# A change to a kernel

A Trainium2 kernel in raw Bass. Each change is traced through the code before it is run; then its result is given, and at the end why.

## The inputs

From the reference program:

~~~python
D_MODEL = 1024
BATCH = 1
SEQ = 512
DEPTH = 2
EPS = 1e-6
D_FF = 4 * D_MODEL
CONV_CH = D_MODEL // 2
CONV_WIDTH = 31
ATTN_HEAD_DIM = 64
ATTN_HEADS = (D_MODEL // 2) // ATTN_HEAD_DIM
ATTN_WIDTH = ATTN_HEADS * ATTN_HEAD_DIM
MOBA_BLOCK = 256
MOBA_TOP_K = 3
MOBA_Q_CHUNK = 32
AB_IN_WIDTH = 2 * CONV_CH + 3 * ATTN_WIDTH
AB_OUT_WIDTH = CONV_CH + ATTN_WIDTH
LRU_WIDTH = D_MODEL
LRU_HEADS = 8
LRU_BLOCK = LRU_WIDTH // LRU_HEADS
LRU_CONV_WIDTH = 4
LRU_C = 8.0
N_EVEN = (DEPTH + 1) // 2
N_ODD = DEPTH // 2
CHUNK = 64
N_META = 16
ROPE_THETA = 10000.0
A_HEADS = 4
A_DK = 128
A_DV = 128
A_CONV = 4
B_HEADS = 4
B_DH = 128
IDX_HEADS = 8
IDX_DIM = 64
TOPK_MAX = 256
TOPK_DIV = 4
Q_BLOCK = 64
D_FF_2 = 2816
FFN_CONV = 3
A_WIDTH = A_HEADS * A_DV
B_WIDTH = B_HEADS * B_DH
IN_SPLITS = (A_HEADS * A_DK, A_HEADS * A_DK, A_WIDTH, A_WIDTH, A_HEADS, A_HEADS,
             B_WIDTH, B_DH, B_DH, IDX_HEADS * IDX_DIM, IDX_DIM, IDX_HEADS)
IN_COLS = sum(IN_SPLITS)
def setup_inputs(seed=0):
    out = dict(first_inputs(seed))
    for name, value in second_inputs(seed + 1).items():
        if name != "x":
            out[name + "_2"] = value
    return out
def setup_inputs(seed=0):
    import zlib
    import numpy as np
    out = dict(_drawn_inputs(seed))
    spreads = {}
    factors = {'ab_ln_g': 3.021,
     'ab_ln_b': 5.101,
     'c_b_r': 8.0,
     'c_b_i': 8.0,
     'a_out_norm_2': 5.944,
     'q_norm_2': 8.0,
     'k_norm_2': 8.0,
     'kidx_norm_2': 5.868,
     'norm_ffn_2': 2.877}
    for name, (base, spread) in spreads.items():
        noise = np.random.default_rng([zlib.crc32(name.encode()), seed]).standard_normal(out[name].shape)
        drawn = base * np.exp(spread * noise) if base else spread * noise
        out[name] = __import__('jax').numpy.asarray(drawn.astype(out[name].dtype))
    for name, factor in factors.items():
        out[name] = (out[name] * factor).astype(out[name].dtype)
    return out
~~~

## The kernel

This version passes the check below. Parts that the changes do not touch are left out, as marked.

~~~python
import math
import concourse.bass as bass
from concourse import mybir
F32 = mybir.dt.float32
F32R = mybir.dt.float32r
ALU = mybir.AluOpType
ACT = mybir.ActivationFunctionType
AX = mybir.AxisListType
P = 128
D = 1024
KT = D // P
SEQ = 512
# ... lines 13 to 20 left out
DH = 64
# ... lines 22 to 96 left out
        for pair in range(4):
# ... lines 98 to 174 left out
    def made(self, sem):
        self.seen[sem.name] = self.seen.get(sem.name, 0) + 1
        self.latest = (sem, self.seen[sem.name])
        return 1
    def mine(self):
        return self.latest
    def next(self, sem, n=1):
# ... lines 182 to 194 left out
NARROW_AT = P - 64 - 8
# ... lines 196 to 201 left out
CONST1 = [("ident", P), ("ones", P)]
# ... lines 203 to 214 left out
def build(nc, stream, xt, vec1, vec2, const1, const2, dist, lru_w, meta, saved_x, out):
# ... lines 216 to 235 left out
    ident = c1[:, C1["ident"][0]:C1["ident"][1]]
# ... lines 237 to 258 left out
    qs = m0.take("queries", [P, 4, SEQ])
    places.append(m0.at)
    ks = m0.take("keys", [P, 4, SEQ])
# ... lines 262 to 268 left out
    vt = m0.take("values_by_token", [P, 4, SEQ])
    bias = m0.take("alibi", [P, 2, SEQ])
    sm = m0.take("softmax", [P, 4, SEQ])
    pt = m0.take("probs_t", [P, 2, 2, SEQ])
    small = m0.take("row_values", [P, 4, 8])
# ... lines 274 to 334 left out
    dt = [four(ub[:, 0, :]), four(ub[:, 1, :])]
    lt, solved, turned, products = small_tiles(ik[:, :]), small_tiles(rt[:, :]), small_tiles(ub[:, 1, :]), small_tiles(bv[:, :])
    gates = [ub[:, 0, :], ub[:, 1, :], sb_[:, 0, :], sb_[:, 1, :]]
    saved_gates = nc.dram_tensor("saved_gates", (KT * P, T), F32, kind="Internal").ap()
    scratch = nc.dram_tensor("unit_scratch", (4 * KIND_PITCH,), F32, kind="Internal")
    def by_token(kind, u):
        return bass.AP(scratch, kind * KIND_PITCH + u * UNIT_PITCH, [[P, P], [HEAD_PITCH, A_HEADS], [1, P]])
    def small_blocks(kind, u):
        n, step = (P, 1) if u else (A_HEADS, P // SMALL)
        return bass.AP(scratch, kind * KIND_PITCH + u * UNIT_PITCH, [[step * BLOCK_PITCH, n], [P, SMALL], [1, SMALL]])
    oh = Area(nc, A + 2 * TILES4, end).take("out_hi", [P, KT, T], F32R)
    ol = Area(nc, W, end).take("out_lo", [P, KT, T], F32R)
    yh = Area(nc, A, end).take("mixed_hi", [P, KT, T], F32R)
    yl = Area(nc, W + 2 * TILES4, end).take("mixed_lo", [P, KT, T], F32R)
    acc = nc.alloc_psum_tensor("acc", [P, 4, 512], F32)
    aux = nc.alloc_psum_tensor("aux", [P, 4, 512], F32)
    def sem(name):
        return nc.alloc_semaphore(name)
    landed = [sem(f"w_landed_{n}") for n in range(RAW_SLOTS)]
    loaded, dist_landed = sem("tables_landed"), sem("distance_landed")
    x_landed = [sem(f"x_landed_{k}") for k in range(KT)]
    lru_landed = sem("lru_weights_landed")
    stored = sem("output_stored")
    w_hi, w_lo, w_used = sem("w_hi_ready"), sem("w_lo_ready"), sem("w_piece_used")
    taken = sem("acc_taken")
    act_seq, dve_seq = sem("act_steps"), sem("dve_steps")
    sq_ready, sq_added, ss_full, root_ready = sem("square_ready"), sem("square_added"), sem("square_sum_full"), sem("root_ready")
    n_hi, n_ready = sem("n_hi_ready"), sem("n_ready")
    h_sq, h_hi, h_ready = sem("hidden_ready"), sem("hidden_hi_ready"), sem("hidden_lo_ready")
    sig_ready = sem("sigmoid_ready")
    pad_clear = sem("pads_clear")
    conv_ready = sem("conv_ready")
# ... lines 367 to 374 stand in the diff
    gelu_ready = sem("gelu_ready")
    xc_gated, x_final = sem("lru_input_gated"), sem("x_final")
    a_ready, m_ready, mult_ready, yc_ready = sem("lru_decay"), sem("lru_square"), sem("lru_mult"), sem("lru_out")
    rate_in, rate_ready = sem("lru_rate_exp"), sem("lru_rate_ready")
    scale_ready, rates_full = sem("norm_scale_ready"), sem("rates_full")
    dsq_ready, dsq_used, dsum_full = sem("head_square_ready"), sem("head_square_used"), sem("head_sums_full")
    droot_ready, gained = sem("head_roots_ready"), sem("gained")
    rot_full, rope_done = sem("turned_full"), sem("rope_done")
    is_full, irelu, iscore = sem("index_logits_full"), sem("index_relu"), sem("index_added")
    vtok_full, vtok_ready = sem("v_tokens_full"), sem("v_tokens_ready")
    bs_full, bshift, bexp, bp_ready = sem("dsa_scores_full"), sem("dsa_shifted"), sem("dsa_exp"), sem("dsa_probs")
    bt_full, bt_ready, bo_full, bo_ready = sem("dsa_turned"), sem("dsa_probs_t"), sem("dsa_out_full"), sem("dsa_out_taken")
    csig, silu_in, silu_out = sem("silu_sigmoid"), sem("silu_in"), sem("silu_out")
    abe_in, abe_out = sem("rates_in"), sem("rates_exp")
    g_in, gcol_full = sem("decay_logs"), sem("decay_sums")
    norms_turned = sem("norms_turned")
    out_sq, out_var, out_root = sem("out_squares_ready"), sem("out_mean_ready"), sem("out_root_ready")
    ot_ready, out_turned = sem("out_by_token_ready"), sem("out_turned")
    ugb_full, udt, udt_exp, ukq_full = sem("row_values_full"), sem("decay_diff"), sem("decay_exp"), sem("products_full")
    egr_ready, unit_made = sem("exp_g_row_ready"), sem("unit_staged")
    scratch_zero, scratch_clear = sem("scratch_zero_ready"), sem("scratch_clear")
    unit_sent = [sem(f"unit_sent_{n}") for n in range(2)]
    blocks_landed = sem("blocks_landed")
    blocks_solved, solved_sent = sem("blocks_solved"), sem("solved_sent")
    mxy_landed = [sem(f"unit_blocks_landed_{n}") for n in range(2)]
    qkt_landed = [sem(f"qk_t_landed_{n}") for n in range(2)]
    utok_full, utok_ready, vb_ready = sem("tokens_full"), sem("tokens_scaled"), sem("v_tokens_copied")
    uct_ready, up1_full, up1_ready = sem("join_block_ready"), sem("join_half_full"), sem("join_half_ready")
    ux_full, ux_ready, uy_full, uy_ready = sem("join_full"), sem("join_ready"), sem("last_join_full"), sem("last_join_ready")
    uw_full, uw_ready = sem("w_full"), sem("w_ready")
    uv_full, uv_ready, uso_full, us_ready, uo_done = sem("v_new_full"), sem("v_new_ready"), sem("step_full"), sem("state_ready"), sem("step_out_taken")
    oz_ready, o_hi, o_ready = sem("out_gated"), sem("out_hi_ready"), sem("out_lo_ready")
# ... lines 407 to 508 left out
    def _(pe):
        c = Counts()
        at = {"piece": 0, "both": False, "block": 0, "evicted": 0}
        def product(job, hi, lo, cols, wait=None):
# ... lines 513 to 520 left out
            for b in range(n):
                if wait is not None:
                    pe.wait_ge(wait, c.next(wait))
                for i, (w, v) in enumerate(((wh, hi), (wh, lo), (wl, hi))):
                    for s in range(1 if one else 2):
                        o = acc[:, 2 * pair_of(job) if paired else bank_of(job), :] if one else \
                            acc[:, 2 * pair_of(job) + s, 0:HALF]
# ... lines 528 to 548 left out
        def fill_wide(blocks):
            for _ in range(blocks):
# ... lines 551 to 554 left out
                for i, (w, v) in enumerate(((wh, nh), (wh, nl), (wl, nh))):
                    mm = pe.matmul(acc[:, bank_of(p), :], w[:, p % W_SLOTS, P * b:P * b + P], v[:, b, ROW],
                                   start=(b == 0 and i == 0), stop=(b == KT - 1 and i == 2))
                at["block"] = (b + 1) % KT
                if b == KT - 1:
                    mm.then_inc(w_used, 1)
                    at["piece"] = p + 1
        def out_blocks(p, a, z, order, hi, lo):
            if a == 0:
                pe.wait_ge(w_lo, p + 1)
                pe.wait_ge(taken, p - 1 if shares(p) else p - 3)
            for n in range(a, z):
                b = order[n]
                pe.wait_ge(y_ready, c.at(y_ready) + n + 1)
                for i, (w, v) in enumerate(((wh, hi), (wh, lo), (wl, hi))):
                    mm = pe.matmul(acc[:, bank_of(p), :], w[:, p % W_SLOTS, P * b:P * b + P], v[b],
                                   start=(n == 0 and i == 0), stop=(n == KT - 1 and i == 2))
            if z == KT:
                mm.then_inc(w_used, 1)
                at["piece"] = p + 1
        def mixer0():
            pe.wait_ge(pad_clear, 1)
            for _ in range(6):
                pe.matmul(aux[:, 3, :], scale[:, 0:P], scale[:, 0:SEQ], start=True, stop=True)
            jobs(1, fresh=n_ready)
            for k in range(KT):
                pe.wait_ge(sq_ready, c.next(sq_ready))
                mm = pe.matmul(aux[:, 0, :], ones, first_squares[k], start=(k == 0), stop=(k == KT - 1))
            mm.then_inc(ss_full, 1)
            jobs(7)
            pe.wait_ge(root_ready, c.next(root_ready))
            jobs(FIRST_FILL - 8)
            def turn_v(pair):
                pe.wait_ge(taken, 11 + 3 * pair)
# ... lines 589 to 595 stand in the diff
            def scores(n):
                pair, i = divmod(n, 4)
                if n:
                    pe.wait_ge(s_shift, 2 * n)
                for hh in range(2):
                    half = slice(DH * hh, DH * hh + DH)
                    pe.matmul(aux[:, hh, 0:P * (i + 1)], qs[half, pair, P * i:P * i + P], ks[half, pair, 0:P * (i + 1)],
                              start=True, stop=True).then_inc(s_full, 1)
            def turn(n):
                pe.wait_ge(s_exp, 2 * n + 2)
                if n:
                    pe.wait_ge(pt_ready, n)
                else:
                    pe.wait_ge(conv_ready, 2)
                for hh in range(2):
                    for b in range(n % 4 + 1):
                        mm = pe.transpose(aux[:, 2 + hh, P * b:P * b + P], sm[:, 2 * (n % 2) + hh, P * b:P * b + P], ident)
                mm.then_inc(pt_full, 1)
            def values(n):
                pair, i = divmod(n, 4)
                pe.wait_ge(pt_ready, n + 1)
                if i == 0:
# ... lines 618 to 637 stand in the diff
            for n in range(ATTN_STEPS + 2):
                if n < ATTN_STEPS:
                    scores(n)
                fill_wide(PAIR_FILL[n] // 2)
                if 1 <= n < ATTN_STEPS + 1:
                    turn(n - 1)
                if n % 4 == 3 and n < 12:
                    turn_v(n // 4 + 1)
                fill_wide(PAIR_FILL[n] - PAIR_FILL[n] // 2)
                if n == 12:
                    pe.wait_ge(taken, FIRST_OUT)
                    pe.wait_ge(conv_ready, 4)
                    for i in range(4):
                        mm = pe.matmul(acc[:, 2, :], ones, cv[:, i, :], start=(i == 0), stop=(i == 3))
                    mm.then_inc(mean_full, 1)
                if n == 13:
                    for i in range(4):
# ... lines 655 to 662 stand in the diff
                    out(FIRST_OUT, 0, 2)
                if n == 15:
                    pe.wait_ge(ln_root, 1)
# ... lines 666 to 672 stand in the diff
            for p in (20, 21, 22):
                out(p, 7, 8)
            for p in range(23, 28):
                out(p, 0, 8)
            c.next(y_ready, KT)
        def mixer1():
            def gates_of(h):
                pe.wait_ge(xc_ready, h + 1)
                if h >= 2:
                    pe.wait_ge(ri_sig, h - 1)
                for g in range(2):
                    mm = pe.matmul(aux[:, 2 * (h % 2) + g, :], lw[:, LRU_HEADS * g + h, :], xc[:, h, :],
                                   start=True, stop=True)
                mm.then_inc(ri_full, 1)
            jobs(1, fresh=n_ready)
            square_sum(SEQ)
            jobs(2)
            pe.wait_ge(root_ready, c.next(root_ready))
            pe.wait_ge(lru_landed, 16)
            for h in range(KT):
                if h >= 2:
                    jobs(1)
                gates_of(h)
            jobs(KT - 1)
            first = at["piece"]
            for a, z in ((0, KT - 2), (KT - 2, KT)):
                for p in range(first, first + 3):
                    out_blocks(p, a, z, range(KT), y1_hi, y1_lo)
            for p in range(first + 3, first + KT):
                out_blocks(p, 0, KT, range(KT), y1_hi, y1_lo)
            c.next(y_ready, KT)
        def mlp1():
# ... lines 705 to 725 left out
        def narrow_product(half):
# ... lines 727 to 730 left out
            for i in range(KT // 2):
                b = KT // 2 * half + i
                pe.wait_ge(n_ready, c.next(n_ready))
                for k, (w, v) in enumerate(((wh, nh), (wh, nl), (wl, nh))):
                    for s in range(2):
                        at_ = 2 * P * i + NARROW_AT
                        mm = pe.matmul(acc[:, 2 * pair_of(p) + s, 0:HALF], w[:, p % W_SLOTS, at_:at_ + P],
# ... lines 738 to 741 left out
        def layer(l):
# ... lines 743 to 754 left out
            for u in range(UNITS):
                mm = pe.transpose(aux[:, 2, 16 * u:16 * u + 16], ub[64:80, 0, first(u):first(u) + P], ident[64:80, 64:80])
# ... lines 757 to 820 left out
            for u in range(UNITS):
                mm = pe.transpose(aux[:, 2, 16 * u:16 * u + 16], rt[0:16, first(u):first(u) + P], ident[0:16, 0:16])
# ... lines 823 to 825 left out
            for u in range(UNITS):
                mm = pe.transpose(aux[:, u // 4, P * (u % 4):P * (u % 4) + P], bv[:, first(u):first(u) + P], ident)
# ... lines 828 to 866 left out
        def branch(p, m, g):
# ... lines 868 to 870 left out
            banks = aux if m % 2 else acc
# ... lines 872 to 881 left out
        def fill(blocks):
# ... lines 883 to 889 left out
            for _ in range(blocks):
                b = at["block"]
                for i, (w, v) in enumerate(((wh, nh), (wh, nl), (wl, nh))):
                    for s in range(2):
                        mm = pe.matmul(acc[:, s, 0:HALF], w[:, p % W_SLOTS, P * b:P * b + P],
# ... lines 895 to 906 left out
        def prepare_keys(u):
# ... lines 908 to 910 left out
            heads(aux[:, 3, :], lambda o, h: mm_(o, gt[:, 1, 4 * u + h:4 * u + h + 1].to_broadcast([P, P]), const("until")))\
# ... lines 912 to 914 left out
            heads(acc[:, 3, :], lambda o, h: mm_(o, dk[:, h, cs], dk[:, h, cs]))
# ... lines 916 to 919 left out
        def tokens(u):
            cs = slice(first(u), first(u) + P)
            heads(aux[:, 0, :], lambda o, h: pe.transpose(o, dk[:, h, cs], ident))
            heads(aux[:, 2, :], lambda o, h: pe.transpose(o, dv[:, h, cs], ident)).then_inc(utok_full, 1)
        def join_half(u, n):
# ... lines 925 to 929 left out
            heads(aux[:, 0, :] if n else acc[:, 2 + (u - 1) % 2, :], lambda o, h: mm_(o, joins[n][:, h, :], mxy[:, u % 2, X_PART, h, :])).then_inc(up1_full, 1)
# ... lines 931 to 941 left out
        def w_and_u(u):
# ... lines 943 to 949 left out
            mm = heads(acc[:, 2 + u % 2, :], lambda o, h: pe.matmul(o, y_in[:, h, :], vb[:, h, :], start=h == 0, stop=True,
# ... lines 951 to 955 left out
        def step_v(v):
            pe.wait_ge(uw_ready, c.next(uw_ready))
            pe.wait_ge(us_ready, c.next(us_ready))
            for h in range(A_HEADS):
                mm = pe.matmul(acc[:, 2 + v % 2, P * h:P * h + P], nwt[:, h, :], states[v % 2][:, h, :],
# ... lines 961 to 977 left out
        def turn_out(v):
            n = P if v else META
            pe.wait_ge(ot_ready, c.next(ot_ready))
            for h in range(A_HEADS):
                mm = pe.transpose(aux[:, 3, P * h:P * h + n], ot[0:n, h, :], ident[0:n, 0:n])
# ... lines 983 to 1020 left out
        def attention():
# ... lines 1022 to 1031 left out
            for j in range(4):
# ... lines 1033 to 1037 left out
                for h in range(B_HEADS):
# ... lines 1039 to 1051 left out
                    if j == 0 and h == 1:
                        pe.wait_ge(bp_ready, c.next(bp_ready))
                        for g in range(B_HEADS):
                            mm = pe.transpose(aux[0:META, 2, META * g:META * g + META], meta_p[0:META, g, :],
                                              ident[0:META, 0:META])
                        mm.then_inc(bt_full, 1)
                    if j == 0 and h == 2:
                        pe.wait_ge(bt_ready, c.next(bt_ready))
                        pe.matmul(acc[:, 2, 0:4 * META], vtok[0:META, 0, :], sb_[0:META, 0, 0:4 * META],
# ... lines 1061 to 1066 left out
                for b in range(j + 3):
                    if b < j + 2:
# ... lines 1069 to 1071 left out
                        for h in range(B_HEADS):
                            mm = pe.transpose(aux[0:rows, TURN_BANKS[b % 2], P * h:P * h + P],
                                              pb[:, h, first(b):first(b) + rows], ident)
# ... lines 1075 to 1080 left out
                    mm = pe.matmul(acc[:, 2, :], vtok[0:rows, v, :], sb_[0:rows, (t + v) % 2, 0:512],
# ... lines 1082 to 1100 left out
    def _(act):
        c = Counts()
        at = {"piece": 0, "split": 0, "squared": False, "high": 0}
        def split(p):
            while at["split"] <= min(p, pieces - 1):
# ... lines 1106 to 1110 left out
                act.activation(wh[:, q % W_SLOTS, 0:n], raw[:, q % RAW_SLOTS, 0:n], ACT.Copy)\
# ... lines 1112 to 1122 left out
        def high(k, gains, s):
            act.activation(nh[:, k, s], x[:, k, s], ACT.Copy, scale=gains(k)).then_inc(n_hi, c.made(n_hi))
# ... lines 1125 to 1159 left out
        def high_twice(k):
            act.activation(nh[:, k, ROW], x[:, k, ROW], ACT.Copy, scale=two_gains[:, k:k + 1])\
                .then_inc(n_hi, c.made(n_hi))
        def last_jobs_twice():
            act.wait_ge(meta_gained, 2)
            act.activation(nh[:, :, 0:META], meta_n[:, :, :], ACT.Copy).then_inc(n_hi, c.made(n_hi))
# ... lines 1166 to 1188 left out
                act.activation(rt[:, :].rearrange("p (s t) -> p s t", s=2), aux[:, 0:2, 0:HALF], ACT.Sqrt,
                               scale=1.0 / D, bias=eps[:, 0:1]).then_inc(root_ready, c.made(root_ready))
        def first_norm():
            for k in range(KT):
                act.wait_ge(x_landed[k], 16)
                high(k, lambda k: vec("mix_norm", k), ROW)
                if k == 0:
                    split(0)
            split(1)
            for k in range(KT):
                act.activation(first_squares[k], x[:, k, ROW], ACT.Square).then_inc(sq_ready, c.made(sq_ready))
            split(AHEAD)
            root(SEQ)
        def mixer0():
            first_norm()
            for i in range(4):
                p = job()
                act.wait_ge(taken, p + 1)
                act.activation(sb_[:, i % 2, 0:SEQ], ub[:, i % 2, 0:SEQ], ACT.Sigmoid)\
                    .then_inc(sig_ready, c.made(sig_ready))
                job()
            def slopes(pair):
                for hh in range(2):
                    act.activation(bias[:, hh, :], distance, ACT.Copy, scale=-2.0 ** (-8.0 * (2 * pair + hh + 1) / HEADS))\
                        .then_inc(bias_ready, c.made(bias_ready))
            def copy_v(pair):
                act.wait_ge(vt_full, pair + 1)
                act.activation(vt[:, :, P * pair:P * pair + P], acc[:, 1, :].rearrange("p (a d) -> p a d", a=4),
                               ACT.Copy).then_inc(vt_copied, c.made(vt_copied))
            def copy_probs(n):
                act.wait_ge(pt_full, n + 1)
                if n >= 2:
# ... lines 1221 to 1229 stand in the diff
                job()
            act.wait_ge(dist_landed, 16)
            slopes(0)
            copy_v(0)
            for n in range(ATTN_STEPS + 2):
                pair, i = divmod(n, 4)
                if n < ATTN_STEPS:
                    w = P * (i + 1)
                    for hh in range(2):
                        t, b = sm[:, 2 * (n % 2) + hh, 0:w], 2 * (n % 2) + hh
                        act.wait_ge(s_shift, 2 * n + hh + 1)
                        act.activation(t, t, ACT.Exp, bias=small[:, 0, b:b + 1], scale=-1.0,
                                       accum_out=small[:, 1 + pair % 2, 2 * i + hh:2 * i + hh + 1])\
                            .then_inc(s_exp, c.made(s_exp))
                if i == 3 and pair < 3:
                    slopes(pair + 1)
                if 1 <= n < ATTN_STEPS + 1:
# ... lines 1247 to 1258 stand in the diff
                    for i in range(4):
                        act.wait_ge(cent_ready, c.next(cent_ready))
                        act.activation(zpad[:, i, 0:SEQ], cv[:, i, :], ACT.Square).then_inc(ln_sq, c.made(ln_sq))
                if n == 13:
                    act.wait_ge(var_full, 1)
# ... lines 1264 to 1270 stand in the diff
                        act.wait_ge(ln_scaled, c.next(ln_scaled))
                        act.activation(zpad[:, i, 0:SEQ], cv[:, i, :], ACT.Silu, scale=vec("ab_ln_g", i),
# ... lines 1273 to 1280 stand in the diff
            def gates_of(h):
                act.wait_ge(ri_full, c.next(ri_full))
                act.activation(rb[:, h, :], aux[:, 2 * (h % 2), :], ACT.Sigmoid, bias=vec("c_b_r", h))\
                    .then_inc(act_seq, c.made(act_seq))
                done = c.mine()
                if h >= 2:
                    act.wait_ge(xc_gated, h - 1)
                act.activation(sb_[:, h % 2, 0:SEQ], aux[:, 2 * (h % 2) + 1, :], ACT.Sigmoid, bias=vec("c_b_i", h))\
                    .then_inc(ri_sig, c.made(ri_sig))
                act.wait_ge(*done)
                act.activation(tb[:, h, :], rb[:, h, :], ACT.Tanh, scale=c8[:, 2, h:h + 1])\
                    .then_inc(tanh_ready, c.made(tanh_ready))
            def decay(h):
                if h >= 4:
                    act.wait_ge(m_ready, h - 3)
                act.activation(decay_squares[h % 4], rb[:, h, :], ACT.Exp, scale=c8[:, 4, h:h + 1])\
                    .then_inc(a_ready, c.made(a_ready))
                act.activation(rb[:, h, :], rb[:, h, :], ACT.Exp, scale=c8[:, 3, h:h + 1])\
                    .then_inc(a_ready, c.made(a_ready))
            def gelu(h):
                act.wait_ge(taken, first_gate + h + 1)
                act.activation(gb[:, h, :], gb[:, h, :], ACT.Gelu_apprx_tanh).then_inc(gelu_ready, c.made(gelu_ready))
            def high_of(h):
                act.wait_ge(yc_ready, h + 1)
                act.activation(y1_hi[h], xc[:, h, :], ACT.Copy).then_inc(y_hi, c.made(y_hi))
            job()
            job()
            act.wait_ge(rate_in, 2)
            for h in range(KT):
                job()
                gates_of(h)
# ... lines 1312 to 1344 left out
        def mlp1(layer):
            norm(lambda k: vec("mlp_norm", 8 * layer + k), SEQ)
            for what, q in mlp_order():
# ... lines 1348 to 1353 left out
                for m in range(KT):
# ... lines 1355 to 1359 left out
                    if what == "up":
                        act.wait_ge(h_sq, c.next(h_sq))
                        act.activation(hid_hi[:, q % 2, m, ROW], sb_[:, m % 2, 0:SEQ], ACT.Copy)\
                            .then_inc(h_hi, c.made(h_hi))
        def layer(l):
# ... lines 1365 to 1380 left out
            def gain(t, name):
                act.activation(t, t, ACT.Copy, scale=vec(name)).then_inc(gained, c.made(gained))
# ... lines 1383 to 1392 left out
            if l == 0:
                act.wait_ge(scratch_zero, 1)
                act.dma_start(bass.AP(scratch, X_PART * KIND_PITCH, [[P, P], [HEAD_PITCH, 2 * UNITS * A_HEADS], [1, P]]),
                              unit_out[:, 0, 0, 0:1, :].to_broadcast([P, 2 * UNITS * A_HEADS, P])).then_inc(scratch_clear, 16)
# ... lines 1397 to 1462 left out
            act.activation(vtok[:, 0:4, :], aux[:, 0, :].rearrange("p (u d) -> p u d", u=4), ACT.Copy)\
                .then_inc(act_seq, c.made(act_seq))
            act.activation(vtok[:, 4, :], aux[:, 1, 0:P], ACT.Copy).then_inc(vtok_ready, c.made(vtok_ready))
# ... lines 1466 to 1483 left out
            for h in range(4):
                act.activation(oh[:, 4 + h, :], ob[:, h, :], ACT.Copy).then_inc(o_hi, c.made(o_hi))
            for m in range(1, KEPT):
                job()
            for h in range(4):
                act.wait_ge(oz_ready, c.next(oz_ready))
                act.activation(oh[:, h, :], dq[:, h, :], ACT.Copy).then_inc(o_hi, c.made(o_hi))
            for m in range(4):
                second_gate(m)
            for m in range(KT):
                job()
                act.wait_ge(mix_ready, c.next(mix_ready))
                act.activation(yh[:, m, :], sqb[:, 0, :], ACT.Copy).then_inc(mix_hi, c.made(mix_hi))
# ... lines 1497 to 1500 left out
            for what, g in FFN_ORDER:
# ... lines 1502 to 1509 left out
                for i in range(a, b):
# ... lines 1511 to 1516 left out
                    act.activation(hid_hi[:, g % 2, i - a, kept], sb_[:, i % 2, kept], ACT.Copy).then_inc(h_hi, c.made(h_hi))
# ... lines 1518 to 1559 left out
        def slot(s, gate_tile):
# ... lines 1561 to 1565 left out
            def half(bank):
                act.wait_ge(up1_full, c.next(up1_full))
                act.activation(p1[:, :, :], by_head(bank), ACT.Copy).then_inc(up1_ready, c.made(up1_ready))
            def new_values(v):
                act.wait_ge(uv_full, c.next(uv_full))
                act.activation(vn[:, :, :], by_head(acc[:, 2 + v % 2, :]), ACT.Copy).then_inc(uv_ready, c.made(uv_ready))
# ... lines 1572 to 1577 left out
            if u < UNITS:
                act.wait_ge(utok_full, c.next(utok_full))
                for h in range(A_HEADS):
                    act.activation(vb[:, h, :], aux[:, 2, P * h:P * h + P], ACT.Copy, scale=norms[:, 0, u, 4 + h:5 + h])\
# ... lines 1582 to 1587 left out
            if joined:
                half(acc[:, 2 + v % 2, :])
# ... lines 1590 to 1612 left out
            if u < UNITS:
                if u:
                    act.wait_ge(uw_full, c.next(uw_full))
                    act.activation(nwt[:, :, :], by_head(aux[:, 0, :]), ACT.Copy, scale=-1.0)\
# ... lines 1617 to 1623 left out
        def attention():
# ... lines 1625 to 1629 left out
            for j in range(4):
# ... lines 1631 to 1639 left out
                for h in range(B_HEADS):
# ... lines 1641 to 1644 left out
                    if j == 0 and h == 1:
                        act.wait_ge(bt_full, c.next(bt_full))
                        act.activation(sb_[0:META, 0, 0:4 * META], aux[0:META, 2, 0:4 * META], ACT.Copy)\
                            .then_inc(bt_ready, c.made(bt_ready))
                    if j == 0 and h == 2:
                        act.wait_ge(bo_full, c.next(bo_full))
                        act.activation(ob[:, :, 0:META], acc[:, 2, 0:4 * META].rearrange("p (h q) -> p h q", h=4), ACT.Copy)\
# ... lines 1652 to 1657 left out
                for b in range(j + 2):
                    rows = P if b else META
                    act.wait_ge(bt_full, c.next(bt_full))
                    act.activation(sb_[0:rows, t % 2, 0:512], aux[0:rows, TURN_BANKS[b % 2], :], ACT.Copy)\
# ... lines 1662 to 1668 left out
                act.activation(ob[:, :, META + P * j:META + P * j + P],
                               acc[:, 2, :].rearrange("p (h q) -> p h q", h=4), ACT.Copy)\
# ... lines 1671 to 1695 left out
    def _(dve):
        c = Counts()
        at = {"piece": 0, "squared": False, "low": 0}
        def step(i):
            i.then_inc(dve_seq, c.made(dve_seq))
            return c.mine()
        def full(cols=T):
# ... lines 1703 to 1705 left out
            if cols == SEQ and p >= starts.get("layer0", pieces):
                return acc[:, 2 * pair_of(p), :]
            return acc[:, bank_of(p), :] if p < starts.get("layer0", pieces) else acc[:, 2 * pair_of(p):2 * pair_of(p) + 2, 0:HALF]
# ... lines 1709 to 1720 left out
        def norm(gains, cols):
# ... lines 1722 to 1724 left out
            for k in range(at["low"], KT):
# ... lines 1726 to 1728 left out
            at["squared"], at["low"] = False, 0
            norm_scale(s)
        def norm_scale(s):
            dve.wait_ge(root_ready, c.next(root_ready))
            dve.reciprocal(scale[:, s], rt[:, s]).then_inc(scale_ready, c.made(scale_ready))
# ... lines 1734 to 1743 left out
        def two_norms_ahead():
# ... lines 1745 to 1748 left out
            dve.tensor_tensor(meta_n[:, :, :], x[:, :, 0:META],
                              g.rearrange("p (k o) -> p k o", o=1).to_broadcast([P, KT, META]), ALU.mult)\
# ... lines 1751 to 1766 left out
        def x_scale():
            dve.wait_ge(x_root, 1)
            dve.wait_ge(*step(dve.reciprocal(ssq[:, ROW], sqb[:, 0, ROW])))
# ... lines 1770 to 1772 left out
        def mixer0():
# ... lines 1774 to 1795 left out
                    else:
                        t.then_inc(conv_ready, c.made(conv_ready))
            for i in range(4):
                a = full()
                if i >= 2:
                    dve.wait_ge(sig_ready, i - 1)
                dve.tensor_tensor(ub[:, i % 2, 0:SEQ], a, scale[:, ROW], ALU.mult).then_inc(taken, c.made(taken))
                if i:
                    convolve(5 + (i > 1))
                a = full()
                dve.tensor_tensor(cv[:, i, :], a, scale[:, ROW], ALU.mult).then_inc(taken, c.made(taken))
                mine = c.mine()
                dve.wait_ge(sig_ready, i + 1)
                dve.wait_ge(*mine)
                latest[i] = step(dve.tensor_tensor(zpad[:, i, CONV_W - 1:], cv[:, i, :], sb_[:, i % 2, 0:SEQ], ALU.mult))
                convolve(5)
            c.next(sig_ready, 4)
            def project(n):
                a = full()
                t = (qs, ks, vs)[n % 3][:, n // 3, :]
                if n % 3 == 0:
                    dve.scalar_tensor_tensor(t, a, -DH ** -0.5, scale[:, ROW], ALU.mult, ALU.mult)\
                        .then_inc(taken, c.made(taken))
                else:
                    dve.tensor_tensor(t, a, scale[:, ROW], ALU.mult).then_inc(taken, c.made(taken))
            def shift(n, hh):
                pair, i = divmod(n, 4)
                w, b = P * (i + 1), 2 * (n % 2) + hh
                if i == 0:
                    dve.wait_ge(bias_ready, 2 * pair + hh + 1)
                if n >= 2 and hh == 0:
                    dve.wait_ge(pt_full, n - 1)
# ... lines 1828 to 1839 stand in the diff
                dve.tensor_tensor(y0_lo[tile], src, y0_hi[tile].bitcast(F32), ALU.subtract)\
                    .then_inc(y_ready, c.made(y_ready))
            for n in range(3):
                project(n)
                convolve(6)
            project(3)
            for n in range(ATTN_STEPS):
                for hh in range(2):
                    shift(n, hh)
# ... lines 1849 to 1854 stand in the diff
                    assert not any(taps.values())
                    low(4, ks[:, 0, :])
                    low(5, ks[:, 1, :])
                if n == 12:
                    dve.wait_ge(mean_full, 1)
                    for i in range(4):
                        dve.scalar_tensor_tensor(cv[:, i, :], acc[:, 2, :], -1.0 / CONV_CH, cv[:, i, :], ALU.mult, ALU.add)\
                            .then_inc(cent_ready, c.made(cent_ready))
                if n == 14:
                    dve.wait_ge(ln_root, 1)
                    dve.wait_ge(*step(dve.reciprocal(ub[:, 0, 0:SEQ], rt[:, 0:SEQ])))
                    for i in range(4):
                        dve.tensor_tensor(cv[:, i, :], cv[:, i, :], ub[:, 0, 0:SEQ], ALU.mult)\
# ... lines 1868 to 1877 stand in the diff
            s = ROW if cols == SEQ else slice(0, T)
            for m in range(KT):
                a = full(cols)
                if back:
                    dve.wait_ge(x_landed[m], 16 + 16 * back)
                if m in written:
                    dve.wait_ge(*written[m])
                xm = x[:, m, ROW] if cols == SEQ else wide(x[:, m, :])
                dve.tensor_tensor(xm, xm, a, ALU.add).then_inc(taken, c.made(taken))
                written[m] = c.mine()
                if twice and m:
                    add_square_twice(m - 1)
                    norm_low(m - 1, two_gains[:, m - 1:m], ROW)
                elif norm_next and m:
                    add_square(m - 1, s)
                    if gains is not None:
                        norm_low(m - 1, gains(m - 1), s)
            at["squared"] = norm_next
            at["low"] = KT - 1 if norm_next and gains is not None else 0
        def log1p(e, tmp, sum_):
            d, s, s2 = tmp
            dve.wait_ge(*step(dve.tensor_scalar(d, e, 2.0, None, ALU.add)))
            dve.wait_ge(*step(dve.reciprocal(d, d)))
            dve.wait_ge(*step(dve.tensor_tensor(s, e, d, ALU.mult)))
            dve.wait_ge(*step(dve.tensor_tensor(s2, s, s, ALU.mult)))
            dve.wait_ge(*step(dve.tensor_scalar(sum_, s2, 1.0 / 17.0, None, ALU.mult)))
            for n in (15, 13, 11, 9, 7, 5, 3):
                dve.wait_ge(*step(dve.scalar_tensor_tensor(sum_, sum_, 1.0 / n, s2, ALU.add, ALU.mult)))
            dve.wait_ge(*step(dve.scalar_tensor_tensor(sum_, sum_, 1.0, s, ALU.add, ALU.mult)))
            dve.wait_ge(*step(dve.tensor_scalar(sum_, sum_, 2.0, None, ALU.mult)))
        def lru_rates():
            lam = v1[:, V1["c_lambda"][0]:V1["c_lambda"][1]]
# ... lines 1910 to 1918 left out
        def mixer1():
# ... lines 1920 to 1955 left out
            def low(h):
                dve.wait_ge(y_hi, c.next(y_hi))
                dve.tensor_tensor(y1_lo[h], xc[:, h, :], y1_hi[h].bitcast(F32), ALU.subtract)\
                    .then_inc(y_ready, c.made(y_ready))
# ... lines 1960 to 1984 left out
            low(0)
# ... lines 1986 to 1988 left out
            low(1)
# ... lines 1990 to 1992 left out
            low(2)
            low(3)
# ... lines 1995 to 1997 left out
            low(4)
            mixed(6)
            low(5)
            mixed(7)
            low(6)
            low(7)
            add_to_x(norm_next=STAGES[-1] != "mix1", gains=lambda k: vec("mlp_norm", 8 + k))
        def mlp1(layer):
            norm(lambda k: vec("mlp_norm", 8 * layer + k), SEQ)
            waiting = []
            def low():
                q, m = waiting.pop(0)
                dve.wait_ge(h_hi, c.next(h_hi))
                dve.tensor_tensor(hid_lo[:, q % 2, m, ROW], sb_[:, m % 2, 0:SEQ],
                                  hid_hi[:, q % 2, m, ROW].bitcast(F32), ALU.subtract)\
                    .then_inc(h_ready, c.made(h_ready))
            for what, q in mlp_order():
# ... lines 2015 to 2026 left out
                for m in range(KT):
# ... lines 2028 to 2031 left out
                    if waiting:
                        low()
# ... lines 2034 to 2036 left out
                low()
        def layer(l):
# ... lines 2039 to 2056 left out
            def all_units(a):
                return a.rearrange("p (o h) -> p o h", o=1).to_broadcast([P, UNITS, 4])
# ... lines 2059 to 2074 left out
            def inverse_root():
                dve.wait_ge(droot_ready, c.next(droot_ready))
                dve.wait_ge(*step(dve.reciprocal(rt[:, :], rt[:, :])))
# ... lines 2078 to 2120 left out
            def scales_by_token():
# ... lines 2122 to 2126 left out
                dve.wait_ge(*step(dve.reciprocal(inverse[:, :, 0:12], norms[:, 0, :, 0:12])))
# ... lines 2128 to 2233 left out
            for m in range(KT):
# ... lines 2235 to 2237 left out
                banks = aux if m % 2 else acc
# ... lines 2239 to 2251 left out
            def low():
                g, i, b = waiting.pop(0)
                dve.wait_ge(h_hi, c.next(h_hi))
                dve.tensor_tensor(hid_lo[:, g % 2, i, kept], sb_[:, b, kept], hid_hi[:, g % 2, i, kept].bitcast(F32),
                                  ALU.subtract).then_inc(h_ready, c.made(h_ready))
            kept = slice(T - last_rows(l), T)
            for what, g in FFN_ORDER:
# ... lines 2259 to 2262 left out
                for i in range(*FFN_THIRDS[g]):
# ... lines 2264 to 2266 left out
                    if waiting:
                        low()
# ... lines 2269 to 2289 left out
                low()
# ... lines 2291 to 2317 left out
        def per_head(a):
            return a.rearrange("p (o i) -> p o i", o=1).to_broadcast([P, A_HEADS, P])
        def per_token(n, u):
            return gt[:, n, 4 * u:4 * u + 4].rearrange("p (h o) -> p h o", o=1).to_broadcast([P, A_HEADS, P])
        def by_head(bank):
            return bank.rearrange("p (h i) -> p h i", h=A_HEADS)
        def prepare(u, l):
# ... lines 2325 to 2339 left out
            step(dve.tensor_tensor(mt, by_head(acc[:, 3, :]), d, ALU.mult))
# ... lines 2341 to 2344 left out
        def solve_blocks(l):
# ... lines 2346 to 2349 left out
            for j in range(SMALL - 1):
# ... lines 2351 to 2353 left out
                dve.wait_ge(*step(dve.tensor_tensor(
                    t, lt[:, :, j, j + 1:].rearrange("p s (n o) -> p s n o", o=1).to_broadcast(shape),
                    solved[:, :, j:j + 1, 0:j + 1].to_broadcast(shape), ALU.mult)))
# ... lines 2357 to 2369 left out
        def scaled_out(v):
            n = P if v else META
            dve.wait_ge(out_root, c.next(out_root))
            dve.wait_ge(*step(dve.reciprocal(row4[0:n, 3, :], row4[0:n, 2, :])))
            dve.wait_ge(*step(dve.tensor_tensor(row4[0:n, 3, :], row4[0:n, 3, :], token_scale[0:n, Q_OUT, 4 * v:4 * v + 4],
                                                ALU.mult)))
            dve.tensor_tensor(ot[0:n, :, :], by_head(aux[0:n, 3, :]),
                              row4[0:n, 3, :].rearrange("p (h o) -> p h o", o=1).to_broadcast([n, A_HEADS, P]), ALU.mult)\
                .then_inc(ot_ready, c.made(ot_ready))
        def slot(s, filler):
# ... lines 2380 to 2405 left out
            if 0 <= v < UNITS - 1:
# ... lines 2407 to 2409 left out
                if v < UNITS - 2:
                    dve.wait_ge(*c.mine())
                    g = glast[:, v + 1, :].rearrange("p (h o) -> p h o", o=1).to_broadcast([P, A_HEADS, P])
# ... lines 2413 to 2436 left out
        def attention(l, filler):
# ... lines 2438 to 2451 left out
            def normalise(j, h):
                w = META + P * (j + 1)
                dve.wait_ge(bexp, c.next(bexp))
                dve.wait_ge(*step(dve.reciprocal(row4[:, 3, h:h + 1], row4[:, 2, h:h + 1])))
# ... lines 2456 to 2461 left out
            def each(a):
                return a.rearrange("p (h o) -> p h o", o=1).to_broadcast([META, 4, META])
# ... lines 2464 to 2469 left out
            dve.wait_ge(*step(dve.reciprocal(row4[0:META, 3, :], row4[0:META, 2, :])))
# ... lines 2471 to 2515 left out
def tables2(np):
# ... lines 2517 to 2519 left out
    for name, dim in (("a", P), ("i", 64)):
# ... lines 2521 to 2524 left out
        low = (i % dim) < half
        parts["turn_" + name] = np.where(low & (p == i + half), -1.0, 0.0) + np.where(~low & (p == i - half), 1.0, 0.0)
# ... lines 2527 to 2594 left out
~~~

## The check

Each version is built for the chip and then run in the instruction-level simulator with its race detector on. The run must end, and the outputs must be finite and agree with the reference within bounds. A version can fail by a data race, a semaphore race, a deadlock, NaN or inf, wrong values, a read of memory that it has not written, or a refusal by the build. The simulator fills memory that was never written with NaN and refuses most reads of bytes that still belong to an earlier tile.

## Change 1, to the kernel above

~~~diff
--- before.py
+++ after.py
@@ -367,8 +367,8 @@
     mean_full, cent_ready, var_full, ln_root = sem("mean_full"), sem("centred"), sem("variance_full"), sem("ln_root")
     ln_sq = sem("ln_square")
     ln_scaled, y_hi, y_ready = sem("ln_scaled"), sem("y_hi_ready"), sem("y_ready")
-    heads_turned, bias_ready = sem("heads_turned"), sem("alibi_ready")
-    vt_full, vt_copied, o_copied = sem("v_turned"), sem("v_copied"), sem("attn_out_copied")
+    heads_spread, bias_ready, sums_ready = sem("head_scales_spread"), sem("alibi_ready"), sem("head_sums_ready")
+    vt_full, vt_copied, spread_copied = sem("v_turned"), sem("v_copied"), sem("head_scales_copied")
     s_full, s_shift, s_exp, heads_scaled = sem("scores_full"), sem("scores_shifted"), sem("scores_exp"), sem("heads_scaled")
     pt_full, pt_ready, o_full = sem("probs_turned"), sem("probs_t_ready"), sem("attn_out_full")
     xc_ready, ri_full, ri_sig, tanh_ready = sem("lru_conv_ready"), sem("lru_gates_full"), sem("lru_sigmoid"), sem("lru_tanh")
@@ -589,7 +589,7 @@
                 if pair:
                     pe.wait_ge(vt_copied, pair)
                 if pair >= 2:
-                    pe.wait_ge(o_copied, pair - 1)
+                    pe.wait_ge(spread_copied, pair - 1)
                 for a in range(4):
                     mm = pe.transpose(acc[:, 1, P * a:P * a + P], vs[:, pair, P * a:P * a + P], ident)
                 mm.then_inc(vt_full, 1)
@@ -618,20 +618,23 @@
                     pe.wait_ge(vt_copied, pair + 1)
                     if pair:
                         pe.wait_ge(heads_scaled, pair)
-                for hh in range(2):
-                    at_ = P * i + DH * hh
-                    for b in range(i + 1):
-                        mm = pe.matmul(acc[:, 0, at_:at_ + DH], pt[:, n % 2, hh, P * b:P * b + P],
-                                       vt[:, b, P * pair + DH * hh:P * pair + DH * hh + DH], start=(b == 0), stop=(b == i))
+                for b in range(i + 1):
+                    for hh in range(2):
+                        mm = pe.matmul(acc[DH * hh:DH * hh + DH, 0, P * i:P * i + P],
+                                       vt[:, b, P * pair + DH * hh:P * pair + DH * hh + DH],
+                                       pt[:, n % 2, hh, P * b:P * b + P], start=(b == 0), stop=(b == i))
                 mm.then_inc(o_full, 1)
-            def turn_heads(pair):
-                pe.wait_ge(heads_scaled, pair + 1)
+            def spread(pair):
+                pe.wait_ge(sums_ready, pair + 1)
                 pe.wait_ge(vt_copied, min(pair + 2, PAIRS))
                 if pair == 3:
-                    pe.wait_ge(o_copied, 3)
-                for a in range(4):
-                    mm = pe.transpose(acc[:, 1, P * a:P * a + P], qs[:, pair, P * a:P * a + P], ident)
-                mm.then_inc(heads_turned, 1)
+                    pe.wait_ge(spread_copied, 3)
+                for i in range(4):
+                    for hh in range(2):
+                        mm = pe.matmul(acc[DH * hh:DH * hh + DH, 1, P * i:P * i + P],
+                                       small[:, 3, 2 * i + hh:2 * i + hh + 1].to_broadcast([P, DH]), ident,
+                                       start=True, stop=True)
+                mm.then_inc(heads_spread, 1)
             def out(p, a, z):
                 out_blocks(p, a, z, OUT_ORDER, y0_hi, y0_lo)
             turn_v(0)
@@ -655,8 +658,8 @@
                         pe.wait_ge(ln_sq, c.next(ln_sq))
                         mm = pe.matmul(acc[:, 3, :], ones, zpad[:, i, 0:SEQ], start=(i == 0), stop=(i == 3))
                     mm.then_inc(var_full, 1)
-                if n in (6, 10, 14):
-                    turn_heads(n // 4 - 1)
+                if n in (5, 9, 13, 16):
+                    spread((n - 4) // 4)
                 if n >= 2:
                     values(n - 2)
                 if n == 14:
@@ -666,7 +669,7 @@
                     out(FIRST_OUT + 1, 0, 2)
             for p in (20, 21):
                 out(p, 2, 3)
-            turn_heads(3)
+            pe.wait_ge(heads_scaled, 4)
             out(22, 0, 3)
             for p in (20, 21, 22):
                 out(p, 3, 7)
@@ -1221,9 +1224,9 @@
                     act.wait_ge(o_full, n - 1)
                 w = P * (n % 4 + 1)
                 act.activation(pt[:, n % 2, :, 0:w], aux[:, 2:4, 0:w], ACT.Copy).then_inc(pt_ready, c.made(pt_ready))
-            def heads_out(pair):
-                act.wait_ge(heads_turned, pair + 1)
-                act.activation(ks[:, pair, :], acc[:, 1, :], ACT.Copy).then_inc(o_copied, c.made(o_copied))
+            def copy_spread(pair):
+                act.wait_ge(heads_spread, pair + 1)
+                act.activation(qs[:, pair, :], acc[:, 1, :], ACT.Copy).then_inc(spread_copied, c.made(spread_copied))
             def y_high(tile, src):
                 act.activation(y0_hi[tile], src, ACT.Copy).then_inc(y_hi, c.made(y_hi))
             for _ in range(FIRST_FILL - 8):
@@ -1247,12 +1250,13 @@
                     copy_probs(n - 1)
                 if i == 3 and pair < 3:
                     copy_v(pair + 1)
-                if n in (6, 10, 14):
-                    heads_out(n // 4 - 1)
+                if n in (5, 9, 13, 16):
+                    copy_spread((n - 4) // 4)
                 for p in PAIR_DONE[n]:
                     at["piece"] = p + 1
                     split(p + 1 + AHEAD)
                 if n == 11:
+                    act.wait_ge(heads_scaled, 2)
                     y_high(4, ks[:, 0, :])
                     y_high(5, ks[:, 1, :])
                 if n == 12:
@@ -1264,7 +1268,7 @@
                     act.activation(rt[:, 0:SEQ], acc[:, 3, :], ACT.Sqrt, scale=1.0 / CONV_CH, bias=eps[:, 0:1])\
                         .then_inc(ln_root, c.made(ln_root))
                 if n == 14:
-                    act.wait_ge(o_copied, 3)
+                    act.wait_ge(heads_scaled, 3)
                     y_high(6, ks[:, 2, :])
                 if n == 16:
                     for i in range(4):
@@ -1273,8 +1277,8 @@
                                        bias=vec("ab_ln_b", i)).then_inc(act_seq, c.made(act_seq))
                         act.wait_ge(*c.mine())
                         y_high(i, zpad[:, i, 0:SEQ])
-            act.wait_ge(heads_turned, 4)
-            y_high(7, acc[:, 1, :])
+            act.wait_ge(heads_scaled, 4)
+            y_high(7, ks[:, 3, :])
             last_jobs(SEQ, STAGES[-1] != "mix0", lambda k: vec("mlp_norm", k))
         def mixer1():
             norm(lambda k: vec("mix_norm", 8 + k), SEQ)
@@ -1828,12 +1832,13 @@
                 dve.wait_ge(s_full, 2 * n + hh + 1)
                 dve.tensor_tensor_reduce(sm[:, b, 0:w], aux[:, hh, 0:w], bias[:, hh, SEQ - w:SEQ], 1.0, 3e38,
                                          ALU.add, ALU.min, small[:, 0, b:b + 1]).then_inc(s_shift, c.made(s_shift))
+            def head_scales(pair):
+                dve.wait_ge(s_exp, 8 * pair + 8)
+                dve.reciprocal(small[:, 3, :], small[:, 1 + pair % 2, :]).then_inc(sums_ready, c.made(sums_ready))
             def scale_heads(pair):
+                dve.wait_ge(spread_copied, pair + 1)
                 dve.wait_ge(o_full, 4 * pair + 4)
-                dve.wait_ge(*step(dve.reciprocal(small[:, 3, :], small[:, 1 + pair % 2, :])))
-                dve.tensor_tensor(qs[:, pair, :].rearrange("p (g d) -> p g d", g=8),
-                                  acc[:, 0, :].rearrange("p (g d) -> p g d", g=8),
-                                  small[:, 3, :].rearrange("p (g o) -> p g o", o=1).to_broadcast([P, 8, DH]), ALU.mult)\
+                dve.tensor_tensor(ks[:, pair, :], acc[:, 0, :], qs[:, pair, :], ALU.mult)\
                     .then_inc(heads_scaled, c.made(heads_scaled))
             def low(tile, src):
                 dve.wait_ge(y_hi, c.next(y_hi))
@@ -1849,6 +1854,8 @@
                 for p in PAIR_DONE[n]:
                     project(p - 8)
                 convolve(min(TAPS[n], sum(len(t) for t in taps.values())))
+                if n in (4, 8, 12):
+                    head_scales(n // 4 - 1)
                 if n in (5, 9, 13):
                     scale_heads(n // 4 - 1)
                 if n == 11:
@@ -1868,10 +1875,11 @@
                             .then_inc(ln_scaled, c.made(ln_scaled))
                 if n == 15:
                     low(6, ks[:, 2, :])
+            head_scales(3)
             scale_heads(3)
             for i in range(4):
                 low(i, zpad[:, i, 0:SEQ])
-            low(7, acc[:, 1, :])
+            low(7, ks[:, 3, :])
             add_to_x(norm_next=STAGES[-1] != "mix0", gains=lambda k: vec("mlp_norm", k))
         written = {}
         def add_to_x(cols=SEQ, back=0, norm_next=True, gains=None, twice=False):
~~~

### Trace

1. The hunks, in order.
- Semaphores: `heads_turned` becomes `heads_spread`, `o_copied` becomes `spread_copied`, `sums_ready` is new.
- PE `turn_v`: pairs 2 and 3 wait on `spread_copied`.
- PE `values`: operands swapped, b outer and hh inner; output in acc bank 0, partitions 64hh..64hh+63, columns P*i.
- PE `spread(pair)` replaces `turn_heads`, bank 1, reading `small[:,3]`.
- Calls at n = 5, 9, 13, 16; after the loop a plain wait for `heads_scaled` 4.
- ACT `copy_spread`: bank 1 to `qs[:, pair]`. `y_high` 4 to 7 read `ks`, after `heads_scaled` waits.
- DVE `head_scales` at n = 4, 8, 12 and the end; `scale_heads` writes `ks[:, pair]` from bank 0 times `qs`; `low(7)` reads `ks[:,3]`.

2. Is the new product right? Stationary `vt[:, b, ...DH]` is [keys, 64], moving `pt[:, n%2, hh, P*b..]` is [keys, 128 queries], so the output is [head channel, query]. The old form gave [query, 64hh+d], which `turn_heads` transposed into [64hh+d, query]. The layouts agree, and the old transpose is no longer needed.

3. Do the interleaved groups break accumulation? For i = 3 the order is (b0,h0 start), (b0,h1 start), (b1,h0), (b1,h1), up to b3. Both groups are open in bank 0. The Trainium skill's PSUM page says that `first_mm` clears bits over the bank times the 32-partition quadrants written, and that groups in different quadrants are independent. Head 0 covers quadrants 0 and 1, head 1 covers 2 and 3. The start of h1 therefore leaves the bits of h0 set. A start at i = 1 clears bits of i = 0 columns, whose groups are finished; the data stay. Both heads have K = 128, so these are column tiles of one row tile; the skill allows these in one bank. Output starts at partitions 0 and 64 with M = 64 are legal.

4. Is `spread` right? The stationary is one column of `small[:,3]` broadcast to 64 columns, the moving operand `ident`: out[m,q] = small[q, 2i+hh]. The exp wrote its sum at `2 * i + hh` for queries of block i on partitions, so partitions 64hh and columns P*i receive the right reciprocals. A broadcast stationary already stands in `gt[...].to_broadcast([P, P])`. Each output is one start/stop matmul in its own block of partitions and columns.

5. `small` rows. `head_scales(0)` waits `s_exp` 8, which are the exps of n = 0..3, two each; pair 3 waits for 32, all sixteen steps. Row 3: `head_scales(1)` on DVE n = 8 overwrites what `spread(0)` reads. DVE passed `spread_copied` 1 at n = 5 in `scale_heads(0)`, which implies `heads_spread` 1 and hence the finished matmuls. The same holds at n = 12 and at the end (`spread_copied` 2 and 3). Rows 1 and 2: exp n = 8 rewrites row 1 read by `head_scales(0)`. That exp waits `s_shift` 17, issued by DVE after `scale_heads(0)`, whose wait came through `sums_ready` 1, PE and ACT, so the reciprocal had completed. Pair 3 against pair 1 is alike.

6. Bank 1. The chain is: `turn_v(0)`, copied; `turn_v(1)` at n = 3, waits `vt_copied` 1, copied as 2; `spread(0)` at n = 5 waits `vt_copied` 2; `turn_v(2)` at n = 7 waits `spread_copied` 1; `spread(1)` at n = 9 waits `vt_copied` 3; `turn_v(3)` at n = 11 waits `spread_copied` 2; `spread(2)` at n = 13 waits `vt_copied` 4; `spread(3)` at n = 16 waits `spread_copied` 3. Every write follows the previous reader. After the loop what `spread(3)` wrote in bank 1 has no later reader than `copy_spread(3)`, which precedes `heads_scaled` 4, awaited before `out(22, 0, 3)`.

7. Bank 0. `scale_heads(0)` waits `o_full` 4; values(4) at PE n = 6 waits `heads_scaled` 1. `out(22...)` waits `heads_scaled` 4, as the removed `turn_heads(3)` did through its own wait. No reader is exposed.

8. `qs` and `ks` overwritten while scores read them? `copy_spread(0)` waits `heads_spread` 1, after scores(3) in PE program order, and the skill says matmuls complete in order. `scale_heads(0)` writes `ks[:,0]` after `o_full` 4, also past scores(3); pair 3 is past scores(15). `project` writes other pairs, or the same pair earlier.

9. Is there a cycle? DVE n = 4: shift(4) waits `bias_ready` 3, from `slopes(1)`, which ACT issues after exp(3); `s_exp` 8 adds nothing new. DVE n = 5: `spread_copied` 1 needs ACT n = 5, which needs PE `spread(0)` at n = 5, which needs `sums_ready` 1 from DVE n = 4. PE passes its n = 5 fills first; the old `o_full` 4 wait, from values(3) at n = 5, stood after the same fills. ACT now blocks one iteration earlier, before the `split` of n = 5; `split(p + 1 + AHEAD)` runs ahead of the pieces, though AHEAD and the table are left out.

10. n = 13: PE needs `ln_sq` from ACT n = 12, which needs `cent_ready` from DVE n = 12; then `spread(2)` needs `sums_ready` 3 from DVE n = 12. ACT `copy_spread(2)` stands before its `var_full` wait, and DVE `scale_heads(2)` follows. ACT n = 14 waits `heads_scaled` 3, already on its way. No loop closes.

11. Tail. DVE n = 15 `low(6)` needs `y_hi` 3 from ACT n = 14. Then `head_scales(3)` gives `sums_ready` 4, PE n = 16 `spread(3)`, ACT n = 16 `copy_spread(3)`, PE n = 17 values(15), `o_full` 16, `heads_scaled` 4. ACT n = 16 `ln_scaled` comes from DVE n = 14. `y_hi` order is 4, 5, 6, 0..3, 7 on both engines.

12. Reads of `ks` by `y_high`: n = 11 waits `heads_scaled` 2, n = 14 waits 3, the last waits 4. `low` on DVE reads its own `ks` bytes after a `y_hi` that followed `heads_scaled`. `tensor_tensor` has one PSUM input, legal. Each new semaphore has one incrementing engine and monotone waits.

13. Does anything live on `ks[:,3]` late? Formerly that tile was dead after scores(15); now it holds pair 3 until `low(7)`. The definitions of `y0_hi` and `y0_lo` are left out, so an overlap cannot be shown or excluded.

14. Weighing: the riskiest printed access is the interleaved accumulation in bank 0, closed by the disjoint quadrants of the two heads; next is the row 3 rewrite, closed by `spread_copied`. No printed line leads to a fault. The unseen placement of the y0 tiles and the fill tables are the residual doubt. Forecast: the version passes.

Verdict before the run: it passes the check (chance of passing: 77 in 100).

### Result

The version passed the check. It also gave the right result on a Trainium2 chip.

## Why change 1 passed

A near version failed with a data race:

~~~text
PsumBankConflict: PSUM bank conflict (core 0): DVE READ(acc) and the earlier PE WRITE(acc) both use PSUM bank 0, partitions 0-31, and nothing orders them: the earlier instruction is PE instruction #769 and engine DVE is only synchronized with PE instructions through #754.
Prior Instruction I-2059 :  PE Matmult out=[dt.float32@acc_set:[[2048, 128], [1, 512]]] in=[dt.float32r@heads_hi_79_set+1024:[[2048, 128], [1, 512]], dt.float32r@w_lo_54_set+2816:[[4096, 128], [1, 128]]] start_tensor_calc=False stop_tensor_calc=False tile_size=(128, 128) tile_position=(0, 0) 
[cut]
~~~

From that version to this one:

~~~diff
--- before.py
+++ after.py
@@ -670,4 +670,5 @@
             for p in (20, 21):
                 out(p, 2, 3)
+            pe.wait_ge(heads_scaled, 4)
             out(22, 0, 3)
             for p in (20, 21, 22):
~~~

Bank 0 of `acc` is where a break was easiest. `scale_heads(3)` reads `acc[:, 0, :]` on DVE after the loop, while PE has more output pieces to start. `out_blocks` waits on `w_lo`, `taken` and `y_ready`; no wait printed in it is on `heads_scaled`. In the kernel before the change, `turn_heads(3)` stood just before `out(22, 0, 3)` and began with `pe.wait_ge(heads_scaled, pair + 1)`, that is 4. The change removes that call. The new `spread(3)` waits on `sums_ready`, which comes before the read, so it gives no such order. `pe.wait_ge(heads_scaled, 4)` restores it.

The near version lacks only that line. Its message has a PE matmul on `heads_hi` and `w_lo` writing all 128 partitions and 512 columns of bank 0, with DVE READ(acc) unordered after it: DVE is synchronized only through PE #754, the write is #769. The message does not name the source lines, but its numbers fit the last of the nine matmuls of `out(22, 0, 3)` against the multiply in `scale_heads(3)`. The `w_lo` offset 2816 is 2 * 1024 + 6 * 128, which is slot 2 of four, where piece 22 falls, and block 6; `start_tensor_calc=False` shows that it is not the first matmul of its group. #754 lies fifteen matmuls earlier, which are the three of `out(20, 2, 3)`, the three of `out(21, 2, 3)` and these nine, so it fits the end of `values(15)`, whose `o_full` `scale_heads(3)` waits for.

The deciding rule is in the message and the PSUM page: two engines on one bank and quadrant must be ordered. The new products, on partitions 0-63 and 64-127, keep their accumulation bits apart, by the same page.

The trace in hindsight. The forecast was right. Step 7 decided it: "`out(22...)` waits `heads_scaled` 4, as the removed `turn_heads(3)` did through its own wait", which is the wait the near version lacks. Step 14 ranked the interleaved accumulation and the row 3 rewrite as riskiest, though the near version broke at the place step 7 closed. Step 7 rested on `bank_of`, which is left out; the message shows an output matmul in bank 0. Step 13 left the place of the y0 tiles open and step 9 left AHEAD and the fill table; the pass, in the simulator and on a chip, shows no fault from them in these runs.

To carry over. When a change removes a PE helper that began with a semaphore wait, check which later PE writes relied on that wait, and that a wait that proves as much still stands before them.
